# A change to a kernel

A Trainium2 kernel in raw Bass. Each change is traced through the code before it is run; then its result is given, and at the end why.

## The inputs

From the reference program:

~~~python
D_MODEL = 1024
BATCH = 1
SEQ = 512
DEPTH = 1
A_HEADS = 8
A_HEAD_DIM = 64
A_WIDTH = A_HEADS * A_HEAD_DIM
Q_LORA_RANK = 256
IDX_HEADS = 4
IDX_DIM = 64
TOPK_MAX = 256
Q_BLOCK = 128
B_WIDTH = 512
B_EXPAND = 128
B_HEADS = B_WIDTH // B_EXPAND
B_HEAD_V = B_WIDTH // B_HEADS
CHUNK = 16
D_FF = 4 * D_MODEL
EPS = 1e-6
COL_SIZES = (Q_LORA_RANK, A_WIDTH, A_WIDTH, IDX_DIM, IDX_HEADS,
             B_WIDTH, B_WIDTH, B_WIDTH, B_WIDTH, D_MODEL, D_MODEL)
D_IN = sum(COL_SIZES)
kernel_name = 'hybrid_dsa_hgrn2_gated_block'
_drawn_inputs = setup_inputs
def setup_inputs(seed: int = 0) -> dict:
    key = jax.random.key(seed)
    ks = jax.random.split(key, 24)
    f32 = jnp.float32
    def nrm(k, shape, fan_in):
        return jax.random.normal(k, shape, f32) * (fan_in ** -0.5)
    def gain(k, shape):
        return 1.0 + 0.05 * jax.random.normal(k, shape, f32)
    def bias(k, shape, s=0.01):
        return s * jax.random.normal(k, shape, f32)
    return {
        'x': jax.random.normal(ks[0], (BATCH, SEQ, D_MODEL), f32),
        'c': jax.random.normal(ks[1], (BATCH, D_MODEL), f32),
        'w_ada': nrm(ks[2], (DEPTH, D_MODEL, 6 * D_MODEL), D_MODEL),
        'b_ada': bias(ks[3], (DEPTH, 6 * D_MODEL), 0.02),
        'norm1_g': gain(ks[4], (DEPTH, D_MODEL)),
        'w_in': nrm(ks[5], (DEPTH, D_MODEL, D_IN), D_MODEL),
        'q_lat_norm_g': gain(ks[6], (DEPTH, Q_LORA_RANK)),
        'w_uq': nrm(ks[7], (DEPTH, Q_LORA_RANK, A_WIDTH), Q_LORA_RANK),
        'w_uq_idx': nrm(ks[8], (DEPTH, Q_LORA_RANK, IDX_HEADS * IDX_DIM), Q_LORA_RANK),
        'q_norm_g': gain(ks[9], (DEPTH, A_HEAD_DIM)),
        'k_norm_g': gain(ks[10], (DEPTH, A_HEAD_DIM)),
        'k_idx_norm_g': gain(ks[11], (DEPTH, IDX_DIM)),
        'hgrn_lb': 0.5 * jax.random.normal(ks[12], (DEPTH + 1, B_WIDTH), f32),
        'hgrn_o_norm_g': gain(ks[13], (DEPTH, B_WIDTH)),
        'w_proj_a': nrm(ks[14], (DEPTH, A_WIDTH, D_MODEL), A_WIDTH),
        'w_proj_b': nrm(ks[15], (DEPTH, B_WIDTH, D_MODEL), B_WIDTH),
        'w_out': nrm(ks[16], (DEPTH, D_MODEL, D_MODEL), D_MODEL),
        'norm2_g': gain(ks[17], (DEPTH, D_MODEL)),
        'w_mlp1': nrm(ks[18], (DEPTH, D_MODEL, D_FF), D_MODEL),
        'b_mlp1': bias(ks[19], (DEPTH, D_FF)),
        'w_mlp2': nrm(ks[20], (DEPTH, D_FF, D_MODEL), D_FF),
        'b_mlp2': bias(ks[21], (DEPTH, D_MODEL)),
    }
def setup_inputs(seed=0):
    import zlib
    import numpy as np
    out = dict(_drawn_inputs(seed))
    spreads = {}
    factors = {'norm1_g': 3.087,
     'q_lat_norm_g': 7.025,
     'q_norm_g': 8.0,
     'k_norm_g': 8.0,
     'k_idx_norm_g': 7.707,
     'hgrn_lb': 5.504,
     'hgrn_o_norm_g': 4.594,
     'b_mlp1': 25.038,
     'b_mlp2': 199.248,
     'norm2_g': 4.742}
    for name, (base, spread) in spreads.items():
        noise = np.random.default_rng([zlib.crc32(name.encode()), seed]).standard_normal(out[name].shape)
        drawn = base * np.exp(spread * noise) if base else spread * noise
        out[name] = __import__('jax').numpy.asarray(drawn.astype(out[name].dtype))
    for name, factor in factors.items():
        out[name] = (out[name] * factor).astype(out[name].dtype)
    return out
~~~

## The kernel

This version passes the check below. Parts that the changes do not touch are left out, as marked.

~~~python
from contextlib import ExitStack
import concourse.bass as bass
from concourse import mybir
F32 = mybir.dt.float32
F32R = mybir.dt.float32r
I8 = mybir.dt.int8
ALU = mybir.AluOpType
ACT = mybir.ActivationFunctionType
AXES = mybir.AxisListType
P = 128
WS = 4
EPS = 1e-6
# ... lines 13 to 16 left out
KC, TB, RC, AC, BH, IH, MH = 8, 4, 2, 4, 4, 4, 16
T, D, R, AW, HD, BW = 512, 1024, 256, 512, 64, 512
# ... lines 19 to 22 left out
assert (KC * P, TB * P, RC * P, AC * P, BH * P, 2 * HD, TOPK) == (D, T, R, AW, BW, P, P)
V_G1, V_G2, V_QG = 8, 16, 24
V_B1 = 26
V_B2 = V_B1 + 2 * MH
# ... lines 27 to 32 left out
N_COL = V_KIG + 8
# ... lines 34 to 37 left out
U_1 = [U_O + KC, U_O + KC + 2 * MH]
U_2 = [u + MH for u in U_1]
N_UNITS = U_2[1] + MH
def hybrid_block(nc, xt, c, cols, ada_t, w_units, out):
    groups = [0] * U_UQ + [4] + [1] * (N_UNITS - U_B)
    for n in U_2:
        groups[n:n + MH] = [0] * MH
# ... lines 45 to 48 left out
    E_1 = [E_O + KC, E_O + 2 * KC + MH]
    E_2 = [e + MH for e in E_1]
# ... lines 51 to 53 left out
    with ExitStack() as ctx:
# ... lines 55 to 72 left out
        u_hi = place("u_hi", RB, [P, MH, T], F32R)
# ... lines 74 to 84 left out
        u_lo = place("u_lo", RA, [P, MH, T], F32R)
        RL = 168 * KB
        XR = 207 * KB
        kw = place("kw", RL, [P, T])
        lat_hi = place("lat_hi", RL + 4 * KB, [P, RC, T], F32R)
        lat_lo = place("lat_lo", RL + 8 * KB, [P, RC, T], F32R)
        kiT = place("kiT", RL + 12 * KB, [P, T])
        qiT = place("qiT", RL + 16 * KB, [P, RC, T])
        sq = place("sq", RL + 20 * KB, [P, 2, T])
# ... lines 94 to 125 left out
        def tile_forms(name, homes):
            return [[(x, place(f"{name}_hi{i}_{x}", o, [P, w, HF], F32R),
                      place(f"{name}_lo{i}_{x}", o + KB * w, [P, w, HF], F32R),
                      place(f"{name}_raw{i}_{x}", o + KB * w, [P, w, HF])) for x, o, w in home]
                    for i, home in enumerate(homes)]
        whole = lambda o: [(0, o, 3)]
        tx = [tile_forms("tx", [whole(o * KB) for o in (182, 188, 194, 207, 160, 176, 213)]
                         + [[(0, 219 * KB, 1), (1, 166 * KB, 1), (2, 200 * KB, 1)]]),
              tile_forms("ty", [whole(o * KB) for o in (176, 182, 188, 194, 160, 207, 213, 64)])]
        t1_raw = place("t1_raw", RA, [P, MH, T])
        wf_home = [24 * KB, 16 * KB, 72 * KB]
        wf_hi = [place(f"wf_hi{i}", o, [P, 7, 2 * P], F32R) for i, o in enumerate(wf_home)]
        wf_home = [40 * KB, 32 * KB, 80 * KB]
        wf_lo = [place(f"wf_lo{i}", o, [P, 7, 2 * P], F32R) for i, o in enumerate(wf_home)]
        wf_raw = [place(f"wf_raw{i}", o, [P, 7, 2 * P]) for i, o in enumerate(wf_home)]
        wf_a = place("wf_a", RA + 38 * KB, [P, 2, 2 * P])
        wf_b = place("wf_b", XR + 12 * KB, [P, 2, 2 * P])
        wf_s = place("wf_s", RL + 4 * KB, [P, 4, 2 * P])
        part = place("part", RL, [P, 2, 2, HF])
        part_n = [place("part_n0", 200 * KB + 3072 + 480, [P, HF]), place("part_n1", RL + 4 * KB, [P, HF])]
        RC_ = 200 * KB
        ident = place("ident", RC_, [P, P])
        ones = place("ones", RC_ + 512, [P, P])
        twins = place("twins", RC_ + 1024, [P, P])
        causal = place("causal", RC_ + 1536, [P, P])
        col = place("col", RC_ + 2048, [P, N_COL])
        mod = place("mod", RC_ + 3072, [P, 6 * KC])
        sc = place("sc", RC_ + 3072 + 192, [P, 64])
        wi_nat = place("wi_nat", RC_ + 3072 + 448, [P, TB, IH])
        top8 = place("top8", RC_ + 3072 + 512, [P, 3, 8])
        smx = place("smx", RC_ + 3072 + 608, [P, 3, AH, TB])
        lvl_mask = place("lvl_mask", RC_ + 3072 + 992, [P, 7, P], I8)
        A1, LBC, OML, XRS, LRS, KRS, LEPS = (sc[:, 0:8], sc[:, 8:12], sc[:, 12:16], sc[:, 16:20], sc[:, 20:24],
                                             sc[:, 24:28], sc[:, 28:32])
        GQK = sc[:, 32:33]
        EPSC = sc[:, 33:34]
        LBD = sc[:, 34:38]
        A2 = sc[:, 40:48]
        ORS = sc[:, 56:60]
        GB2 = sc[:, 48:56]
        KIG = col[0:HD, V_KIG:V_KIG + 1]
        SHIFT1, SCALE1, GATE1, SHIFT2, SCALE2, GATE2 = (mod[:, 8 * i:8 * i + 8] for i in range(6))
        bank = [ctx.enter_context(nc.psum_tensor(f"bank{i}", [P, T], F32)) for i in range(8)]
        def sem(name):
            return ctx.enter_context(nc.semaphore(name))
        c_loaded, col_loaded = sem("c_loaded"), sem("col_loaded")
        c_spread, cs_ready, cact_ready = sem("c_spread"), sem("cs_ready"), sem("cact_ready")
        x_loaded = [sem(f"x_loaded{i}") for i in range(KC // 2)]
        ada_loaded = [sem(f"ada_loaded{i}") for i in range(NR)]
        ada_used = sem("ada_used")
        ada2_loaded, ada2_used = [sem("ada2_loaded_even"), sem("ada2_loaded_odd")], sem("ada2_used")
        w_loaded = [sem(f"w_loaded{i}") for i in range(WS)]
        hi_ready, lo_ready = sem("hi_ready"), sem("lo_ready")
        ones_ready, consts_ready, consts_step = sem("ones_ready"), sem("consts_ready"), sem("consts_step")
        dve_own, act_own = sem("dve_own"), sem("act_own")
        lb_ready, gqk_ready = sem("lb_ready"), sem("gqk_ready")
        xsq_ready, xsq_added, xsq_summed, xroot_ready, xspread = (
            sem("xsq_ready"), sem("xsq_added"), sem("xsq_summed"), sem("xroot_ready"), sem("xspread"))
# ... lines 184 to 189 stand in the diff
        lat_summed, lat_root = sem("lat_summed"), sem("lat_root")
        qi_done, qi_taken, v_unit, v_ready = sem("qi_done"), sem("qi_taken"), sem("v_unit"), sem("v_ready")
        qsq_ready, qsq_summed, q_rooted, q_ready = (sem("qsq_ready"), sem("qsq_summed"), sem("q_rooted"),
                                                    sem("q_ready"))
        sq_ready, sq_summed, rt_ready, rt_used = (sem("sq_ready"), sem("sq_summed"), sem("rt_ready"),
                                                  sem("rt_used"))
        mod_ready = sem("mod_ready")
        t_ready, t_hi, t_lo = sem("t_ready"), sem("t_hi"), sem("t_lo")
        group_done, lin_evac = sem("group_done"), sem("lin_evac")
        wi_turned, wi_ready = sem("wi_turned"), sem("wi_ready")
        score_done, rel_ready, rel_used = sem("score_done"), sem("rel_ready"), sem("rel_used")
        i_done = sem("i_done")
        hg_sig, f_ready, k_ready, e_ready, silu_ready = (sem("hg_sig"), sem("f_ready"), sem("k_ready"),
                                                         sem("e_ready"), sem("silu_ready"))
        lvl_ready, lvl_done, lvl_taken = sem("lvl_ready"), sem("lvl_done"), sem("lvl_taken")
        ks_ready, ks_turned, kn_ready, kv_done, s_ready, o_done = (
            sem("ks_ready"), sem("ks_turned"), sem("kn_ready"), sem("kv_done"), sem("s_ready"),
            sem("o_done"))
        on_ready, o_turned = sem("on_ready"), sem("o_turned")
        osq_ready, osq_summed, ort_ready, o_ready, obhi_ready, ob_ready = (
            sem("osq_ready"), sem("osq_summed"), sem("ort_ready"), sem("o_ready"), sem("obhi_ready"),
            sem("ob_ready"))
        logit_done, logit_masked, exp_done, prob_ready = (
            sem("logit_done"), sem("logit_masked"), sem("exp_done"), sem("prob_ready"))
        prob_turned, probT_ready, pv_done, oahi_ready, oa_ready = (
            sem("prob_turned"), sem("probT_ready"), sem("pv_done"), sem("oahi_ready"), sem("oa_ready"))
        sqo_ready, sqo_added, orow_summed, orow_ready, orow_spread = (
            sem("sqo_ready"), sem("sqo_added"), sem("orow_summed"), sem("orow_ready"), sem("orow_spread"))
        proj_taken = sem("proj_taken")
        out_half, half_evac = sem("out_half"), sem("half_evac")
        sigb_ready = sem("sigb_ready")
        sum_ready, mh_ready, merged_ready = sem("sum_ready"), sem("mh_ready"), sem("merged_ready")
        u_hi_ready = sem("u_hi_ready")
        tform_ready, tform_hi, pair_ready = sem("tform_ready"), sem("tform_hi"), sem("pair_ready")
        gb_ready, bias_ready = sem("gb_ready"), sem("bias_ready")
        wsum_ready, wform_ready, wform_hi = sem("wsum_ready"), sem("wform_ready"), sem("wform_hi")
        quad_done, bank_done, p1_ready = sem("quad_done"), sem("bank_done"), sem("p1_ready")
        out_written, tail_written = sem("out_written"), sem("tail_written")
        assert G[U_1[0]] % 2 == 0 and G[U_1[1]] % 2 == 0
        block = ctx.enter_context(nc.Block())
        ds = bass.ds
        OFF_Q = [P * b * (b + 1) // 2 for b in range(TB)]
        OFF_K = [0, 512, 896, 1152]
        PAIRS = AH // 2
        SCORE_BANK = [7, 0, 1, 2]
        V_BANK = 3
        Q_BANK = [0, 1, 7, 2]
        ADA_PAIR = [0, 0, 3, 6, 8]
        U_F = U_B + 2 * BH
        def hg_slot(which, h):
            return {"k": 0, "q": 1, "e": 4, "f": 5}[which] + 2 * (h % 2)
        def hg(which, h):
            return hg_x[:, hg_slot(which, h)]
        def hg_halves(which, h, H):
            return bass.AP(tensor=hg_x, offset=hg_slot(which, h) * T,
                           ap=[[8 * T, P], [2 * H, T // (2 * H)], [T + H, 2], [1, H]])
        def hg_ends(h, H):
            return bass.AP(tensor=hg_x, offset=hg_slot("f", h) * T + 2 * H - 1,
# ... lines 248 to 411 left out
                for i, m in enumerate((M_H, M_H + 1)):
                    pool.wait_ge(sqo_ready, M_H + 3 * x + i + 1)
                    pool.wait_ge(sqo_added, M_H - 1 + 2 * x + i)
                    nc.gpsimd.tensor_tensor(sq_acc[:, t], sq_acc[:, t], sq_o[:, m % 2, t],
                                            ALU.add).then_inc(sqo_added, 1)
        @block.scalar
        def _(act):
            own = [0]
            def step(ins):
                own[0] += 1
                ins.then_inc(act_own, 1)
                act.wait_ge(act_own, own[0])
            act.dma_start(c_row[0:1, :], c).then_inc(c_loaded, 16)
            act.dma_start(col[:], cols).then_inc(col_loaded, 16)
            def split_hi(n, s=None, width=8):
                if s is None:
                    s = n % WS
                    act.wait_ge(w_loaded[s], 16 * (n // WS + 1))
                nc.scalar.activation(w_hi[:, s, 0:width], w_raw[:, s, 0:width], ACT.Copy).then_inc(hi_ready, 1)
            def x_square(k):
                act.wait_ge(x_loaded[k // 2], 16)
                nc.scalar.activation(x_sq[:, k], xT[:, k], ACT.Square).then_inc(xsq_ready, 1)
            def c_sigmoid(j):
                act.wait_ge(c_spread, j + 1)
                nc.scalar.activation(c_sig[:, j * T:(j + 1) * T], bank[j][:], ACT.Sigmoid).then_inc(cs_ready, 1)
            act.wait_ge(ones_ready, 1)
            nc.scalar.activation(warm[:, 0:2], ident[:, 0:2], ACT.Sigmoid)
            x_square(0)
            x_square(1)
            c_sigmoid(0)
            x_square(2)
            x_square(3)
            c_sigmoid(1)
            x_square(4)
            x_square(6)
            x_square(7)
            nc.scalar.activation(warm[:, 2:4], ident[:, 2:4], ACT.Sqrt)
            act.wait_ge(xsq_summed, KC // 2)
            nc.scalar.activation(XRS, bank[7][:, 0:T:P], ACT.Sqrt, scale=1.0 / D, bias=EPSC
                                 ).then_inc(xroot_ready, 1)
            split_hi(0, width=NA)
            for k in range(KC):
                act.wait_ge(xn_ready, k + 1)
                act.wait_ge(a1_ready, k + 1)
                nc.scalar.activation(h_hi[:, k], tmp[:, k % 2], ACT.Identity, scale=A1[:, k:k + 1],
                                     bias=SHIFT1[:, k:k + 1]).then_inc(t_hi, 1)
                if k >= 2:
                    act.wait_ge(t_lo, k - 1)
                nc.scalar.activation(h_full[:, k % 2], tmp[:, k % 2], ACT.Identity, scale=A1[:, k:k + 1],
                                     bias=SHIFT1[:, k:k + 1]).then_inc(hfull_ready, 1)
                if k + 1 < KC:
                    if k + 1 >= WS:
                        act.wait_ge(slice_done, k + 1 - WS + 1)
                    split_hi(k + 1, width=NA)
            act.wait_ge(slice_done, 5)
            split_hi(U_UQI, width=4)
            act.wait_ge(slice_done, 6)
            split_hi(U_V)
# ... lines 470 to 481 stand in the diff
                act.wait_ge(a_done, 4 + j)
                nc.scalar.activation(kT[:, j], bank[V_BANK + j][:], ACT.Copy).then_inc(k_taken, 1)
            act.wait_ge(ki_summed, 1)
            nc.scalar.activation(KRS, bank[2][:, 0:TB], ACT.Sqrt, scale=1.0 / HD, bias=EPSC
                                 ).then_inc(ki_root, 1)
            split_hi(U_V + 2)
            for m in range(2):
                act.wait_ge(qi_done, m + 1)
                nc.scalar.activation(qiT[:, m], bank[SCORE_BANK[m]][:], ACT.Copy).then_inc(qi_taken, 1)
            act.wait_ge(lb_ready, 1)
            act.wait_ge(lat_summed, 1)
            nc.scalar.activation(LRS, bank[1][:, 0:TB], ACT.Sqrt, scale=1.0 / R, bias=EPSC
                                 ).then_inc(lat_root, 1)
            split_hi(U_V + 3)
            nc.scalar.activation(LBC, LBC, ACT.Exp)
            nc.scalar.activation(OML, OML, ACT.Exp).then_inc(lb_ready, 1)
            nsq = [0]
            def square(src, buf=sq):
                s = nsq[0]
                nsq[0] += 1
                if s >= 2:
                    act.wait_ge(sq_summed, s - 1)
                nc.scalar.activation(buf[:, s % 2], src, ACT.Square).then_inc(sq_ready, 1)
            def root(j, s_last, dst, width):
                act.wait_ge(sq_summed, s_last + 1)
                nc.scalar.activation(dst, bank[6 + j % 2][:], ACT.Sqrt, scale=1.0 / width,
                                     bias=EPSC).then_inc(rt_ready, 1)
            def take(g, dst):
                act.wait_ge(group_done, g + 1)
                nc.scalar.activation(q_sq[:, g], bank[Q_BANK[g]][:], ACT.Square).then_inc(qsq_ready, 1)
                nc.scalar.activation(dst, bank[Q_BANK[g]][:], ACT.Copy).then_inc(lin_evac, 1)
            nrel = [0]
            def relus(qb):
                n = (qb + 1) * P
                for h in range(IH):
                    s = nrel[0]
                    nrel[0] += 1
                    act.wait_ge(score_done, s + 1)
                    if s >= 2:
                        act.wait_ge(rel_used, s - 1)
                    nc.scalar.activation(rel[:, s % 2, 0:n], bank[SCORE_BANK[h]][:, 0:n], ACT.Relu,
                                         scale=HD ** -0.5 * IH ** -0.5).then_inc(rel_ready, 1)
            act.wait_ge(v_unit, 1)
            split_hi(U_UQ)
            relus(1)
            relus(2)
            act.wait_ge(v_unit, 2)
            split_hi(U_B)
            relus(3)
            act.wait_ge(v_unit, 3)
            split_hi(U_B + 1)
            act.wait_ge(v_unit, 4)
            for sb in range(TB):
                nc.scalar.activation(v_nat[:, sb], bank[V_BANK + sb][:], ACT.Copy).then_inc(v_ready, 1)
            split_hi(U_B + 2)
            for j in range(AC):
                take(j, qT[:, j])
            split_hi(U_B + 3)
# ... lines 540 to 550 left out
            def hg_keys(h):
                act.wait_ge(f_ready, h + 1)
                nc.scalar.activation(hg("k", h), hg("f", h), ACT.Identity, scale=-1.0,
# ... lines 554 to 581 left out
            def o_square(h):
# ... lines 583 to 585 left out
                nc.scalar.activation(osq[:], bank[5][:], ACT.Square).then_inc(osq_ready, 1)
            def o_root(h):
                act.wait_ge(osq_summed, h + 1)
                nc.scalar.activation(ORS, ORS, ACT.Sqrt, scale=1.0 / P, bias=EPSC).then_inc(ort_ready, 1)
# ... lines 590 to 651 left out
            for p in range(PAIRS + 1):
# ... lines 653 to 658 left out
                if p < PAIRS:
                    for t, qb, e in heads(p):
                        act.wait_ge(logit_masked, 8 * p + t + 1)
                        w = pr[:, e, OFF_Q[qb]:OFF_Q[qb] + (qb + 1) * P]
                        nc.scalar.activation(w, w, ACT.Exp, scale=-1.0, bias=smx[:, 1, 2 * p + e, qb:qb + 1],
# ... lines 664 to 681 left out
            for m in range(M_H):
# ... lines 683 to 685 left out
                nc.scalar.activation(sq_o[:, m % 2], xT[:, m], ACT.Square).then_inc(sqo_ready, 1)
                split_hi(U_O + m + WS)
            def half_square(m, x):
# ... lines 689 to 694 left out
                nc.scalar.activation(sq_o[:, m % 2, t], xT[:, m, t], ACT.Square).then_inc(sqo_ready, 1)
            def half_root(x):
                act.wait_ge(orow_summed, x + 1)
                b = slice(2 * x, 2 * x + 2)
                nc.scalar.activation(ORS[:, b], bank[7][:, b], ACT.Sqrt, scale=1.0 / D,
# ... lines 700 to 712 left out
            half_hi(0, 2)
            half_hi(0, 3)
            half_hi(0, 4)
            half_square(M_H + 1, 1)
            half_hi(0, 5)
            split_hi(U_O + M_H + 1 + WS)
            half_hi(0, 6)
            half_hi(0, 7)
            half_square(M_H + 2, 1)
            split_hi(U_O + M_H + 2 + WS)
            half_root(1)
            for k in range(KC):
                half_hi(1, k)
            def up_relu(h, j):
                act.wait_ge(group_done, G[U_1[h] + j + 1])
                act.wait_ge(t_lo, T_U + MH * h + j - 1)
                if h and j < 2:
                    act.wait_ge(lin_evac, E_1[1])
                nc.scalar.activation(relu_u[:, j % 2], up_bank(h, j)[:], ACT.Relu,
                                     bias=col[:, V_B1 + MH * h + j:V_B1 + MH * h + j + 1]).then_inc(lin_evac, 1)
            def up_square(h, j):
                w = T if j % 2 else HF
                act.wait_ge(lin_evac, E_1[h] + j + 1)
                nc.scalar.activation(u_hi[:, j, 0:w], relu_u[:, j % 2, 0:w], ACT.Square).then_inc(u_hi_ready, 1)
            def tforms_hi(h, i):
                act.wait_ge(tform_ready, 4 * (KC * h + i + 1))
                for _, hi, _, raw in tx[h][i]:
                    nc.scalar.activation(hi[:], raw[:], ACT.Copy)
                nc.scalar.activation(u_hi[:, 2 * i, HF:T], t1_raw[:, 2 * i, HF:T], ACT.Copy).then_inc(tform_hi, 1)
            def blocks_hi(h, n):
                form_slot_free(act, h, n)
                act.wait_ge(*raw_loaded(h, n))
                nc.scalar.activation(wf_hi[n % RING[h]][:, W_12:W_11 + 1], raw_forms(h, n)[:, W_12:W_11 + 1],
                                     ACT.Copy).then_inc(wform_hi, 1)
            def sums_hi(h, n):
                hi = wf_hi[n % RING[h]]
                act.wait_ge(wform_ready, 2 * (NQ * h + n + 1))
                if n == 1:
                    nc.scalar.activation(hi[:, W_S1:W_S2], wf_a[:], ACT.Copy)
                    nc.scalar.activation(hi[:, W_S2:W_S4 + 1], wf_b[:], ACT.Copy).then_inc(wform_hi, 1)
                else:
                    sums = wf_raw[n % RING[h]][:, W_S1:W_S4 + 1] if in_place(h, n) else wf_s[:]
                    nc.scalar.activation(hi[:, W_S1:W_S4 + 1], sums, ACT.Copy).then_inc(wform_hi, 1)
            def first_part(h, q):
                act.wait_ge(bank_done, 3 * (4 * h + q) + 1)
                act.wait_ge(lin_evac, E_2[h] + max(0, 2 * q - 1))
                nc.scalar.activation(part[:, 0, 0], part_bank(h, q, 0)[:, 0:HF], ACT.Copy).then_inc(p1_ready, 1)
            def out_bias(m):
                act.wait_ge(gb_ready, 1)
                nc.scalar.activation(xT[:, m], xT[:, m], ACT.Identity, bias=GB2[:, m:m + 1]).then_inc(bias_ready, 1)
            for h in range(2):
                if h:
                    act.wait_ge(quad_done, NQ - 1)
                    split_hi(U_1[1])
                    split_hi(U_1[1] + 1)
                    first_part(0, KC // 2 - 1)
                    act.wait_ge(quad_done, NQ)
                    split_hi(U_1[1] + 2)
# ... lines 771 to 782 stand in the diff
                sums_hi(h, 0)
                up_relu(h, MH - 2)
                up_square(h, MH - 2)
                if h == 0:
                    out_bias(KC - 2)
                blocks_hi(h, 1)
                sums_hi(h, 1)
                up_relu(h, MH - 1)
                if h:
                    blocks_hi(h, 2)
                up_square(h, MH - 1)
                if h:
                    sums_hi(h, 2)
                    blocks_hi(h, 3)
                    sums_hi(h, 3)
                    tforms_hi(h, KC - 1)
                else:
                    blocks_hi(h, 2)
                    sums_hi(h, 2)
                    tforms_hi(h, KC - 1)
                    out_bias(KC - 1)
                for n in range(4 if h else 3, NQ):
                    if n >= 3 + RING[h] and (n - 3 - RING[h]) % 4 == 0:
                        first_part(h, (n - 3 - RING[h]) // 4)
                    blocks_hi(h, n)
                    sums_hi(h, n)
            first_part(1, KC // 2 - 1)
            act.wait_ge(lin_evac, E_2[1] + KC - 1)
            act.dma_start(out_v[KC - 1][:, T // 2:T], xT[:, KC - 1, T // 2:T]).then_inc(tail_written, 16)
            act.wait_ge(tail_written, 16)
        @block.vector
        def _(dve):
            own = [0]
            def step(ins):
                own[0] += 1
                ins.then_inc(dve_own, 1)
                dve.wait_ge(dve_own, own[0])
            v = nc.vector
            dve.wait_ge(col_loaded, 16)
            step(v.tensor_tensor(LBD, col[:, V_LB:V_LB + BH], col[:, V_LB + BH:V_LB + 2 * BH], ALU.max))
            v.tensor_tensor(LBC, col[:, V_LB:V_LB + BH], LBD, ALU.subtract)
            v.tensor_tensor(OML, col[:, V_LB + BH:V_LB + 2 * BH], LBD, ALU.subtract).then_inc(lb_ready, 1)
            v.tensor_tensor(GQK, col[:, V_HQ:V_HQ + 1], col[:, V_HK:V_HK + 1], ALU.mult).then_inc(gqk_ready, 1)
            def x_add(p):
                dve.wait_ge(xsq_ready, [2, 4, 5, 7][p])
                v.tensor_tensor(x_sq[:, 2 * p], x_sq[:, 2 * p], x_sq[:, 2 * p + 1], ALU.add).then_inc(xsq_added, 1)
            def c_product(j):
                dve.wait_ge(cs_ready, j + 1)
                v.tensor_tensor(c_act[:, j * T:(j + 1) * T], c_sig[:, j * T:(j + 1) * T], bank[j][:],
                                ALU.mult).then_inc(cact_ready, 1)
            x_add(0)
            c_product(0)
            x_add(1)
            c_product(1)
            dve.wait_ge(x_loaded[2], 16)
            step(v.tensor_tensor(x_sq[:, 5], xT[:, 5], xT[:, 5], ALU.mult))
            x_add(2)
            x_add(3)
            dve.wait_ge(cact_ready, 2)
            def ada_dot1(i):
                f = i // 2 + (0 if i % 2 else KC)
                dve.wait_ge(ada_loaded[i % NR], 16 * (i // NR + 1))
                if i >= 2:
                    dve.wait_ge(ada_used, i - 1)
                v.tensor_tensor_reduce(out=ada_drop[:, i % 2], in0=ada_raw[:, i % NR], in1=c_act[:], scale=1.0,
                                       scalar=col[:, V_BADA + f:V_BADA + f + 1], op0=ALU.mult, op1=ALU.add,
                                       accum_out=mod[:, f:f + 1]).then_inc(ada_used, 1)
            def split_part(n, width):
                dve.wait_ge(hi_ready, n + 1)
                v.tensor_tensor(w_lo[:, n % WS, 0:width], w_raw[:, n % WS, 0:width],
                                w_hi[:, n % WS, 0:width].bitcast(F32), ALU.subtract).then_inc(lo_ready, 1)
            def gain1(k):
                dve.wait_ge(ada_used, 2 * k + 2)
                v.scalar_tensor_tensor(out=A1[:, k:k + 1], in0=SCALE1[:, k:k + 1], scalar=1.0,
                                       in1=col[:, V_G1 + k:V_G1 + k + 1], op0=ALU.add, op1=ALU.mult
                                       ).then_inc(a1_ready, 1)
            ada_dot1(0)
            dve.wait_ge(xroot_ready, 1)
            v.reciprocal(XRS, XRS).then_inc(xroot_ready, 1)
            ada_dot1(1)
            dve.wait_ge(xspread, 1)
            for k in range(KC):
                v.tensor_tensor(tmp[:, k % 2], xT[:, k], bank[7][:], ALU.mult).then_inc(xn_ready, 1)
                gain1(k)
                split_part(k, NA)
                if k + 1 < KC:
                    ada_dot1(2 * k + 2)
                dve.wait_ge(hfull_ready, k + 1)
                v.tensor_tensor(h_lo[:, k], h_full[:, k % 2], h_hi[:, k].bitcast(F32), ALU.subtract
                                ).then_inc(t_lo, 1)
                if k + 1 < KC:
                    ada_dot1(2 * k + 3)
# ... lines 875 to 885 stand in the diff
            dve.wait_ge(ki_spread, 1)
            dve.wait_ge(kw_ready, 1)
            for r in (0, HD):
                v.scalar_tensor_tensor(out=kiT[r:r + HD, :], in0=kw[0:HD, :], scalar=KIG, in1=bank[2][0:HD, :],
                                       op0=ALU.mult, op1=ALU.mult).then_inc(ki_ready, 1)
            dve.wait_ge(lat_root, 1)
            v.scalar_tensor_tensor(out=LEPS, in0=LRS, scalar=EPS, in1=LRS, op0=ALU.mult, op1=ALU.mult)
            step(v.reciprocal(LRS, LRS))
            dve.wait_ge(wi_turned, 1)
            v.tensor_tensor(wi_nat[:], bank[1][:, 8:8 + TB * IH].rearrange("p (b h) -> p b h", b=TB),
                            LRS.unsqueeze(2).to_broadcast([P, TB, IH]), ALU.mult).then_inc(wi_ready, 1)
            def split_lo(n):
                dve.wait_ge(hi_ready, n + 1 - (MH if n >= U_2[0] else 0))
                v.tensor_tensor(w_lo[:, n % WS], w_raw[:, n % WS], w_hi[:, n % WS].bitcast(F32),
                                ALU.subtract).then_inc(lo_ready, 1)
            def scaled(x, k):
                s = KC * x + k
                if s >= 2:
                    dve.wait_ge(t_lo, KC + s - 1)
                t = HALF[x]
                v.scalar_tensor_tensor(out=tmp[:, s % 2, 0:T // 2], in0=xT[:, k, t], scalar=A2[:, k:k + 1],
                                       in1=bank[6 - x][:, t], op0=ALU.mult, op1=ALU.mult).then_inc(t_ready, 1)
            def lows(x, k):
                s = KC * x + k
                t = HALF[x]
                dve.wait_ge(t_hi, KC + s + 1)
                v.scalar_tensor_tensor(out=h_lo[:, k, t], in0=tmp[:, s % 2, 0:T // 2], scalar=SHIFT2[:, k:k + 1],
                                       in1=h_hi[:, k, t].bitcast(F32), op0=ALU.add, op1=ALU.subtract
                                       ).then_inc(t_lo, 1)
            def head_norm(j, dst, g, rr):
                dve.wait_ge(rt_ready, j - 6)
                step(v.reciprocal(rr, rr))
                v.scalar_tensor_tensor(out=dst, in0=dst, scalar=g, in1=rr, op0=ALU.mult,
                                       op1=ALU.mult).then_inc(rt_used, 1)
            dve.wait_ge(wi_ready, 1)
            dve.wait_ge(consts_ready, 1)
            s = 0
            for qb in range(1, TB):
                n = (qb + 1) * P
                for h in range(IH):
                    dve.wait_ge(rel_ready, s + 1)
                    w = wi_nat[:, qb, h:h + 1]
                    if h == 0:
                        v.tensor_scalar(score[:, qb, 0:n], rel[:, s % 2, 0:n], w, None,
                                        ALU.mult).then_inc(rel_used, 1)
                    else:
                        dve.wait_ge(rel_used, s)
                        v.scalar_tensor_tensor(out=score[:, qb, 0:n], in0=rel[:, s % 2, 0:n], scalar=w,
                                               in1=score[:, qb, 0:n], op0=ALU.mult,
                                               op1=ALU.add).then_inc(rel_used, 1)
                    s += 1
                dve.wait_ge(rel_used, s)
                diag = score[:, qb, qb * P:n]
                step(v.tensor_tensor(diag, diag, causal[:], ALU.add))
            base_own = own[0]
            assert base_own >= 2
            for i in range(TOPK // 8):
                for r in range(2):
# ... lines 944 to 996 left out
            def head_out(h):
# ... lines 998 to 1000 left out
                v.scalar_tensor_tensor(out=hg_t[:], in0=bank[7][:], scalar=col[:, V_OG + h:V_OG + h + 1],
# ... lines 1002 to 1094 left out
            def ada_add(i):
# ... lines 1096 to 1100 left out
                v.tensor_tensor_reduce(out=ada_drop2[:], in0=src[:], in1=c_act[:], scale=1.0,
                                       scalar=col[:, V_BADA + f:V_BADA + f + 1], op0=ALU.mult, op1=ALU.add,
# ... lines 1103 to 1108 left out
            for p in range(PAIRS + 1):
# ... lines 1110 to 1114 left out
                if p < PAIRS:
# ... lines 1116 to 1120 left out
                    for t, qb, e in heads(p):
# ... lines 1122 to 1124 left out
                        v.tensor_tensor_reduce(
                            out=pr[:, e, OFF_Q[qb]:OFF_Q[qb] + n], in0=bank[LOGIT_BANK[p > 0][t % 4]][:, 0:n],
                            in1=score[:, qb, 0:n], scale=q_root[:, qb, 2 * p + e:2 * p + e + 1], scalar=-TAKEN, op0=ALU.add, op1=ALU.min,
# ... lines 1128 to 1170 left out
            v.scalar_tensor_tensor(out=A2, in0=SCALE2, scalar=1.0, in1=col[:, V_G2:V_G2 + KC],
# ... lines 1172 to 1220 left out
            def up_tile(h, j):
# ... lines 1222 to 1224 left out
                dve.wait_ge(u_hi_ready, MH * h + j + 1)
# ... lines 1226 to 1300 left out
            for h in range(2):
# ... lines 1302 to 1308 left out
                for j in range(MH - 2):
# ... lines 1310 to 1314 left out
                    if j < MH - WS:
# ... lines 1316 to 1318 left out
                    if h == 0 and j == KC - 1:
                        dve.wait_ge(ada2_used, 4 * KC)
                        v.tensor_tensor(GB2, GATE2, col[:, V_B2:V_B2 + KC], ALU.mult).then_inc(gb_ready, 1)
# ... lines 1322 to 1325 left out
                up_tile(h, MH - 2)
                forms_lo(h, 1)
                if h:
                    sums(h, 2)
                    up_tile(h, MH - 1)
# ... lines 1331 to 1335 left out
                else:
                    up_tile(h, MH - 1)
# ... lines 1338 to 1353 left out
        def _(pe):
# ... lines 1355 to 1364 left out
                end.then_inc(group_done, 1)
            def h_rhs(t):
                return lambda k: t[:, k]
            def row_sums(b0, c0, src, kp, first, last):
                for b in range(TB):
                    end = mm(bank[b0][:, c0 + b:c0 + b + 1], src[0:kp, b * P:(b + 1) * P], ones[0:kp, 0:1],
                             start=first and b == 0, stop=last and b == TB - 1)
                return end
            def row_spread(b0, r):
                for b in range(TB):
                    end = nc.tensor.transpose(bank[b0][:, b * P:(b + 1) * P], r[:, b:b + 1].to_broadcast([P, P]),
                                              ident[:])
                return end
            def idle_products(count):
                for _ in range(count):
                    mm(bank[6][:, 0:P], ones[:], ident[:], start=True, stop=True)
            pe.wait_ge(ones_ready, 1)
            pe.wait_ge(c_loaded, 16)
            for j in range(2):
                mm(bank[j][:], ones[0:1, :], c_row[0:1, j * T:(j + 1) * T], start=True, stop=True
                   ).then_inc(c_spread, 1)
            for p in range(KC // 2):
                pe.wait_ge(xsq_added, p + 1)
                for b in range(TB):
                    t = slice(b * P, (b + 1) * P)
                    end = mm(bank[7][:, t], x_sq[:, 2 * p, t], ones[:], start=p == 0 and b == 0,
                             stop=p == KC // 2 - 1 and b == TB - 1)
                end.then_inc(xsq_summed, 1)
            idle_products(3)
            pe.wait_ge(xroot_ready, 2)
            row_spread(7, XRS).then_inc(xspread, 1)
            idle_products(5)
            def a_pass(w, k, h, units, first=False, last=False):
                for u in units:
                    end = mm(bank[u][:], w[:, k % WS, u], h[:, k], start=first, stop=last)
                return end
            pe.wait_ge(cact_ready, 2)
            for k in range(KC - 1):
                pe.wait_ge(hi_ready, k + 1)
                pe.wait_ge(t_hi, k + 1)
                a_pass(w_hi, k, h_hi, range(NA), first=k == 0)
                pe.wait_ge(lo_ready, k + 1)
                a_pass(w_lo, k, h_hi, range(NA))
                pe.wait_ge(t_lo, k + 1)
                a_pass(w_hi, k, h_lo, range(NA)).then_inc(slice_done, 1)
            k = KC - 1
            pe.wait_ge(hi_ready, k + 1)
            pe.wait_ge(t_hi, k + 1)
            a_pass(w_hi, k, h_hi, range(NA))
            pe.wait_ge(lo_ready, k + 1)
            pe.wait_ge(t_lo, k + 1)
            for u in range(NA):
                a_pass(w_lo, k, h_hi, (u,))
                a_pass(w_hi, k, h_lo, (u,), last=True).then_inc(a_done, 1)
            pe.wait_ge(kwsq_ready, 1)
            pe.wait_ge(kw_ready, 1)
            row_sums(2, 0, kw_sq, HD, True, True).then_inc(ki_summed, 1)
            pe.wait_ge(lo_ready, U_UQI + 1)
            pe.wait_ge(lat_ready, RC)
            for m in range(2):
                b = SCORE_BANK[m]
                for i, j in enumerate((m, 2 + m)):
                    mm(bank[b][:], w_hi[:, U_UQI % WS, j], lat_hi[:, i], start=i == 0, stop=False)
                    mm(bank[b][:], w_hi[:, U_UQI % WS, j], lat_lo[:, i], start=False, stop=False)
                    end = mm(bank[b][:], w_lo[:, U_UQI % WS, j], lat_hi[:, i], start=False, stop=i == 1)
                end.then_inc(qi_done, 1)
            pe.wait_ge(ki_root, 2)
            row_spread(2, KRS).then_inc(ki_spread, 1)
            pe.wait_ge(latsq_added, 1)
            for b in range(TB):
                end = nc.tensor.transpose(bank[1][:, 8 + b * IH:8 + (b + 1) * IH],
                                          kw[HD:HD + IH, b * P:(b + 1) * P], ident[HD:HD + IH, HD:HD + IH])
            end.then_inc(wi_turned, 1)
            row_sums(1, 0, lat_sq, P, True, True).then_inc(lat_summed, 1)
            ns = [0]
            def sum_square(j, first, last, ones_, buf=sq):
                s = ns[0]
                ns[0] += 1
                pe.wait_ge(sq_ready, s + 1)
                if first and j >= 9:
                    pe.wait_ge(rt_ready, j - 8)
                mm(bank[6 + j % 2][:], ones_[:], buf[:, s % 2], start=first, stop=last
                   ).then_inc(sq_summed, 1)
            def sum_squares(j, n, ones_):
                for i in range(n):
                    sum_square(j, i == 0, i == n - 1, ones_)
            nscore = [0]
            def scores(qb):
                n = (qb + 1) * P
                for h in range(IH):
                    r = HD * (h % 2)
                    s = nscore[0]
                    nscore[0] += 1
                    if s >= IH:
                        pe.wait_ge(rel_ready, s - IH + 1)
                    mm(bank[SCORE_BANK[h]][:, 0:n], qiT[r:r + HD, h // 2, qb * P:(qb + 1) * P], kiT[r:r + HD, 0:n],
                       start=True, stop=True).then_inc(score_done, 1)
            def values_step(k):
                n = U_V + k // 2
                if k % 2 == 0:
                    pe.wait_ge(lo_ready, n + 1)
                if k == 0:
                    pe.wait_ge(k_taken, AC)
                j = slice(4 * (k % 2), 4 * (k % 2) + 4)
                wh, wl = (w[:, n % WS, j].rearrange("p j n -> p (j n)") for w in (w_hi, w_lo))
                for sb in range(TB):
                    t = slice(sb * P, (sb + 1) * P)
                    b = V_BANK + sb
                    mm(bank[b][:], h_hi[:, k, t], wh, start=k == 0, stop=False)
                    mm(bank[b][:], h_lo[:, k, t], wh, start=False, stop=False)
                    end = mm(bank[b][:], h_hi[:, k, t], wl, start=False, stop=k == KC - 1)
                if k % 2:
                    end.then_inc(v_unit, 1)
            values_step(0)
            values_step(1)
            pe.wait_ge(qi_taken, 2)
            pe.wait_ge(ki_ready, 2)
            pe.wait_ge(wi_ready, 1)
            scores(1)
            values_step(2)
            scores(2)
            values_step(3)
# ... lines 1487 to 1491 left out
            for m in range(AC):
                product(U_UQ % WS, Q_BANK[m], h_rhs(lat_hi), h_rhs(lat_lo), [4 * k + m for k in range(RC)])
# ... lines 1494 to 1828 left out
            def quads(h, n, kinds=range(7)):
# ... lines 1830 to 1837 left out
                if q == 0:
                    pe.wait_ge(t_lo, T_U + MH * h + 4 * g + 4)
# ... lines 1840 to 1872 left out
def kernel(**inputs):
# ... lines 1874 to 1899 left out
    for half in range(2):
        units[U_1[half]:U_1[half] + MH] = up[MH * half:MH * half + MH]
        quads = (a["w_mlp2"][0][MH * P * half:MH * P * (half + 1)].reshape(4, 2, 2, P, KC // 2, 2, P)
                 .transpose(4, 0, 5, 2, 3, 1, 6))
        kinds = [quads[:, :, d, f] for d, f in ((0, 1), (1, 1), (0, 0), (1, 0))]
        units[U_2[half]:U_2[half] + MH] = np.stack(kinds, axis=3).reshape(MH, P, D)
    cols = np.zeros((P, N_COL), np.float32)
    for first, name in ((V_G1, "norm1_g"), (V_G2, "norm2_g"), (V_QG, "q_lat_norm_g"), (V_B1, "b_mlp1"),
# ... lines 1908 to 1920 left out
~~~

## The check

Each version is built for the chip and then run in the instruction-level simulator with its race detector on. The run must end, and the outputs must be finite and agree with the reference within bounds. A version can fail by a data race, a semaphore race, a deadlock, NaN or inf, wrong values, a read of memory that it has not written, or a refusal by the build. The simulator fills memory that was never written with NaN and refuses most reads of bytes that still belong to an earlier tile. The race detector takes semaphore waits and drains, with what follows from them, as order. Queue order serves between TensorE's matmuls and transposes, except in the row-tile case below; on another engine it does not order a compute instruction's write after an earlier compute instruction's read, whatever the distance. It also counts as data races, when nothing orders them, two engines on one PSUM bank and 32-partition quadrant, reads included; two matmuls from different row tiles of one tiling mode into one bank and quadrant; and two Pool instructions in which different Q7 cores both read or both write the same 16 partitions, the cores being counted from each operand's start partition. A wait on an engine's compute instruction covers its earlier compute instructions. Most reads of SBUF or PSUM bytes last written under another tensor's name are refused, padding included.

## Change 1, to the kernel above

~~~diff
--- before.py
+++ after.py
@@ -184,6 +184,7 @@
         a1_ready, xn_ready, hfull_ready = sem("a1_ready"), sem("xn_ready"), sem("hfull_ready")
         slice_done, a_done = sem("slice_done"), sem("a_done")
         lat_ready, latsq_ready, latsq_added = sem("lat_ready"), sem("latsq_ready"), sem("latsq_added")
+        lathi_ready = sem("lathi_ready")
         kw_ready, kwsq_ready, k_taken = sem("kw_ready"), sem("kwsq_ready"), sem("k_taken")
         ki_summed, ki_root, ki_spread, ki_ready = (sem("ki_summed"), sem("ki_root"), sem("ki_spread"),
                                                    sem("ki_ready"))
@@ -470,12 +471,14 @@
             for k in range(RC):
                 act.wait_ge(a_done, k + 1)
                 nc.scalar.activation(lat_hi[:, k], bank[k][:], ACT.Identity,
-                                     scale=col[:, V_QG + k:V_QG + k + 1])
-                nc.scalar.activation(sq[:, k], bank[k][:], ACT.Square).then_inc(latsq_ready, 1)
+                                     scale=col[:, V_QG + k:V_QG + k + 1]).then_inc(lathi_ready, 1)
             act.wait_ge(a_done, 3)
             nc.scalar.activation(kw[0:HD + IH, :], bank[2][0:HD + IH, :], ACT.Copy).then_inc(kw_ready, 1)
             act.wait_ge(t_lo, KC)
             nc.scalar.activation(kw_sq[0:HD, :], bank[2][0:HD, :], ACT.Square).then_inc(kwsq_ready, 1)
+            for k in range(RC):
+                act.wait_ge(lat_ready, k + 1)
+                nc.scalar.activation(sq[:, k], bank[k][:], ACT.Square).then_inc(latsq_ready, 1)
             act.wait_ge(slice_done, 7)
             split_hi(U_V + 1)
             for j in range(AC):
@@ -771,12 +774,14 @@
                     split_hi(U_1[1] + 3)
                 for j in range(MH - 2):
                     up_relu(h, j)
+                    if h == 0 and j == 2:
+                        tforms_hi(0, 0)
                     up_square(h, j)
                     if j < MH - WS:
                         split_hi(U_1[h] + WS + j)
                     if h == 0 and j >= KC:
                         out_bias(j - KC)
-                    if j % 2 and j < MH - 3:
+                    if j % 2 and j < MH - 3 and (h or j > 1):
                         tforms_hi(h, j // 2)
                 blocks_hi(h, 0)
                 tforms_hi(h, KC - 2)
@@ -875,11 +880,12 @@
                 else:
                     split_part(U_UQI, 4)
             for k in range(RC):
-                dve.wait_ge(latsq_ready, k + 1)
+                dve.wait_ge(lathi_ready, k + 1)
                 v.scalar_tensor_tensor(out=lat_lo[:, k], in0=bank[k][:], scalar=col[:, V_QG + k:V_QG + k + 1],
                                        in1=lat_hi[:, k].bitcast(F32), op0=ALU.mult, op1=ALU.subtract
                                        ).then_inc(lat_ready, 1)
             dve.wait_ge(t_lo, KC)
+            dve.wait_ge(latsq_ready, RC)
             v.tensor_tensor(lat_sq[:], sq[:, 0], sq[:, 1], ALU.add).then_inc(latsq_added, 1)
             dve.wait_ge(ki_root, 1)
             v.reciprocal(KRS, KRS).then_inc(ki_root, 1)
~~~

### Trace

1. The diff in order.
   - Hunk 1 adds semaphore `lathi_ready`.
   - Hunk 2 (ACT): the `lat_hi[:, k]` activation now increments `lathi_ready`. The two `Square` reads of `bank[0]` and `bank[1]` into `sq` move below the `kw_sq` square, each behind `lat_ready >= k+1`.
   - Hunk 3 (ACT): `tforms_hi(0, 0)` moves from after `up_square(0, 1)` to between `up_relu(0, 2)` and `up_square(0, 2)`, and its old call is masked.
   - Hunk 4 (DVE): `lat_lo` waits on `lathi_ready` in place of `latsq_ready`, and `lat_sq` gains a wait `latsq_ready >= RC`.

2. New semaphore counts, RC = 2. ACT raises `lathi_ready` to 1 and 2, and DVE waits for 1 and 2. ACT raises `latsq_ready` to 1 and 2, and DVE waits for 2 before `lat_sq`. Each has one incrementing engine, so no wait can be met by a stranger's increment in the printed lines.

3. Can the new cycle ACT → DVE → ACT stall? ACT issues both `lat_hi` without waiting for DVE's latent work. DVE then writes `lat_lo` 0 and 1, giving `lat_ready` 1 and 2. ACT passes `kw` (`a_done` 3) and `kw_sq` (`t_lo` 8, raised by DVE's earlier `h_lo` loop), then squares. DVE gets `latsq_ready` 2 and adds. `ki_root` comes from a later ACT instruction that needs `ki_summed`, and PE raises that after `kwsq_ready` and `kw_ready`. No cycle appears.

4. Do ACT and DVE now meet on bank k? For k = 0: the ACT `lat_hi` read completes before `lathi_ready` 1, DVE reads bank 0 and raises `lat_ready` 1, and ACT squares after it. The same holds for bank 1 with counts 2 and 2. The pairs are separated by completion semaphores, so ACT and DVE do not collide there.

5. Who overwrites banks 0 and 1 next? On bank 1, PE waits `latsq_added >= 1` before the transposes into `bank[1][:, 8 + ...]`. That increment follows `lat_sq`, which follows `latsq_ready` 2, so both squares are finished.

6. Bank 0: `SCORE_BANK = [7, 0, 1, 2]`, and the query-index loop `for m in range(2)` writes bank 7 at m = 0 and bank 0 at m = 1. Its waits are `kwsq_ready` 1, `kw_ready` 1, `lo_ready >= U_UQI + 1` and `lat_ready >= RC`; none stands between m = 0 and m = 1. Is `Square` of `bank[0]` finished under them?
   - `kwsq_ready` is raised by the ACT instruction just ahead of the squares, so it covers only earlier ACT work.
   - `lo_ready` for `U_UQI` comes from `split_part(U_UQI, 4)`, ahead of the DVE latent loop, and its ACT half precedes `lat_hi`.
   - `lat_ready` 2 follows `lathi_ready` 2 only. Before the change it followed `latsq_ready` 2, which was what covered the squares.
   Nothing therefore orders ACT's read of bank 0 before PE's `start=True` write to bank 0.

7. Is there an order the other way? The square waits for `lat_ready` 1, which is not a PE event. PE's first m = 1 matmul can be reached with `lat_ready` at 2 while ACT is still squaring. The six bank 7 matmuls give time but no semaphore. The Trainium skill's PSUM page states that TensorE writing and ScalarE reading one bank and quadrant together is a collision, and asks for a semaphore guard per bank. Both accesses span all 128 partitions. The pair is unordered on every run.

8. The move of `tforms_hi(0, 0)`: at h = 0 the old call at j = 1 is skipped by `(h or j > 1)`; j = 3 still calls index 1, and h = 1 is untouched. `tform_hi` still counts 1 for index 0, then 2. It writes `u_hi[:, 0, HF:T]` while `up_square(0, 2)` writes row 2, so rows stay distinct. `up_relu(0, 2)` waits on `group_done` and `t_lo`, both of which predate the move; the DVE lines that consume `tform_hi` are left out, so no fault can be read there.

9. Legality: `lat_hi`, `sq` and the PSUM sources are the same operands as before, on the same engines. `sq` is written by ACT before DVE reads it, behind `latsq_ready` 2.

10. Weighing: the hang question closes in step 3, and the `tforms_hi` move shows no printed fault. The certain fault is bank 0, where ACT's delayed `Square` and PE's `qi` matmuls have no ordering. The race detector works from semaphore order rather than timing, so a data race on PSUM bank 0 is the forecast.

Verdict before the run: it fails with a data race (chance of passing: 4 in 100).

### Result

The version failed with a data race.

~~~text
PsumBankConflict: PSUM bank conflict (core 0): PE WRITE(bank0) and the earlier Activation READ(bank0) both use PSUM bank 0, partitions 0-31, and nothing orders them: the earlier instruction is Activation instruction #45 and engine PE is only synchronized with Activation instructions through #44.
Prior Instruction I-864 : ACT Activation wait:S[lat_ready]>=1 out=[dt.float32@sq_77_set:[[1024, 128], [1, 512]]] in=[dt.float32@bank0_set:[[512, 128], [1, 512]], 0, 1, 0] func=ActivationFunctionType.Square  update:S[latsq_ready]++1
Current Instruction I-4322 :  PE Matmult out=[dt.float32@bank0_set:[[512, 128], [1, 512]]] in=[dt.float32r@lat_hi_73_set:[[1024, 128], [1, 512]], dt.float32r@w_hi_50_set+128:[[4096, 128], [1, 128]]] start_tensor_calc=True stop_tensor_calc=False tile_size=(128, 128) tile_position=(0, 0) 
~~~

## Trying a fix

Step 6 found it: Activation #45 (I-864) is the `Square` of `bank0`, while PE's `start=True` Matmult I-4322 is covered only through #44, the `kw_sq` square. PE needs `latsq_ready >= 1` before the m = 1 writes; `bank7` at m = 0 needs nothing.

~~~diff
--- before.py
+++ after.py
@@ -1430,4 +1430,6 @@
             for m in range(2):
                 b = SCORE_BANK[m]
+                if m:
+                    pe.wait_ge(latsq_ready, 1)
                 for i, j in enumerate((m, 2 + m)):
                     mm(bank[b][:], w_hi[:, U_UQI % WS, j], lat_hi[:, i], start=i == 0, stop=False)
~~~

`latsq_ready` 1 completes with the `bank[0]` square, so the PE write follows it. ACT's second increment follows the counted first one. The squares need `lat_ready` from DVE and nothing from PE's query products, so no cycle forms. Bank 1 stays covered by `latsq_added`. The remaining risk is the moved `tforms_hi(0, 0)`, whose consumers are left out; it comes later but still before row 2's square, so a second fault is unlikely. Chance of passing: 90 in 100.

The patched version passed the check.

The run confirms that one PE wait clears the race in the simulator; the patched version was not run on a chip. The patch cures the fault: it orders the bank 0 write behind the bank 0 square. It gives up only the overlap of that square with the m = 1 products, while the bank 7 products and the square of `bank[1]` stay free of it. The run passed with both moves in place, neither tested alone.

## Why change 1 failed

A wait covers what its semaphore's increment follows, and nothing later on that engine. Before the change the DVE wait `dve.wait_ge(latsq_ready, k + 1)` stood ahead of each `lat_lo`, so PE's `pe.wait_ge(lat_ready, RC)` reached both squares through DVE. The Trainium skill's PSUM page says that a TensorE write and a ScalarE read meeting in one bank and quadrant raise an error and spoil data, so a chip is exposed whenever the two overlap in time.

The trace in hindsight. The forecast was right. Steps 6 and 7 decided it: they name the waits that stop short of the moved square and find no order the other way. The count of six bank 7 matmuls recounts correctly (two values of i, three products each). Step 8 left the `tforms_hi` consumers open because their lines are left out; the patched version keeps that move and passes, so the check raised no fault from it. Step 5's closing of bank 1 by `latsq_added` also stands in the patched version.

To carry over. When a PSUM read is moved later on its engine and the semaphore chain is rewired around it, check each later access of that bank by another engine, reads included where they meet in a quadrant, for an order that still reaches the moved read, including one that ran only through another engine.
